# A change to a kernel

A Trainium2 kernel in raw Bass. Each change is traced through the code before it is run; then its result is given, and at the end why.

## The inputs

From the reference program:

~~~python
D_MODEL = 1024
BATCH = 1
SEQ = 512
DEPTH = 2
DEC_BATCH = 8
DEC_SEQ = 4
PAST_LEN = 1024
PAGE_SIZE = 128
HEAD_DIM = 64
SCALE = HEAD_DIM ** -0.5
ROPE_THETA = 10000.0
EPS = 1e-6
TINY = 1e-30
N_MIXERS = 2
N_A_LAYERS = (DEPTH + 1) // 2
N_B_LAYERS = DEPTH // 2
DIL_PATTERNS = ((128, 1), (512, 4), (2048, 16))
N_GROUPS_A = len(DIL_PATTERNS)
HEADS_A = 8
WIDTH_A = HEADS_A * HEAD_DIM
QKV_A = 3 * N_GROUPS_A * WIDTH_A
IN_A = QKV_A + WIDTH_A
HEADS_B = D_MODEL // HEAD_DIM
KV_HEADS_B = 4
GQA_B = HEADS_B // KV_HEADS_B
WIDTH_B = HEADS_B * HEAD_DIM
KVW_B = KV_HEADS_B * HEAD_DIM
N_KV_B = 6
CMP_LEN = 32
CMP_STRIDE = 16
CMP_RATIO = CMP_LEN // CMP_STRIDE
CMP_HIDDEN = 128
SEL_BLOCK = 64
SEL_TOPN = 16
WIN_B = 512
IN_B = WIDTH_B + N_KV_B * KVW_B + 3 * HEADS_B + WIDTH_B
BAND_QB = 128
SEL_QB = 32
kernel_name = 'hybrid_dilated_nsa_decoder_step'
_drawn_inputs = setup_inputs
def setup_inputs(seed: int = 0) -> dict:
    key = jax.random.key(seed)
    ks = jax.random.split(key, 24)
    f32 = jnp.float32
    n_pages = PAST_LEN // PAGE_SIZE
    n_used = DEC_BATCH * n_pages
    n_pool = n_used + max(1, n_used // 4)
    def nrm(k, shape, scale=1.0):
        return jax.random.normal(k, shape, f32) * scale
    inp = {}
    inp['x_prompt'] = nrm(ks[0], (BATCH, SEQ, D_MODEL))
    inp['x_sample'] = nrm(ks[1], (DEC_BATCH, DEC_SEQ, D_MODEL))
    for g, (win, _) in enumerate(DIL_PATTERNS):
        inp['cache_dil_' + str(g)] = nrm(ks[2 + g], (N_A_LAYERS, DEC_BATCH, min(win, PAST_LEN), 2, HEADS_A, HEAD_DIM))
    inp['cache_nsa_paged'] = nrm(ks[5], (N_B_LAYERS, n_pool, PAGE_SIZE, 4, KV_HEADS_B, HEAD_DIM))
    inp['cache_nsa_win'] = nrm(ks[6], (N_B_LAYERS, DEC_BATCH, min(WIN_B, PAST_LEN), 2, KV_HEADS_B, HEAD_DIM))
    inp['page_table'] = jax.random.permutation(ks[7], n_pool)[:n_used].reshape(DEC_BATCH, n_pages).astype(jnp.int32)
    inp['a_norm'] = 1.0 + nrm(ks[8], (N_A_LAYERS, D_MODEL), 0.02)
    inp['a_w_in'] = nrm(ks[9], (N_A_LAYERS, D_MODEL, IN_A), D_MODEL ** -0.5)
    inp['a_q_norm'] = 1.0 + nrm(ks[10], (N_A_LAYERS, HEAD_DIM), 0.02)
    inp['a_k_norm'] = 1.0 + nrm(ks[11], (N_A_LAYERS, HEAD_DIM), 0.02)
    inp['a_w_out'] = nrm(ks[12], (N_A_LAYERS, WIDTH_A, D_MODEL), WIDTH_A ** -0.5)
    inp['b_norm'] = 1.0 + nrm(ks[13], (N_B_LAYERS, D_MODEL), 0.02)
    inp['b_w_in'] = nrm(ks[14], (N_B_LAYERS, D_MODEL, IN_B), D_MODEL ** -0.5)
    inp['b_q_norm'] = 1.0 + nrm(ks[15], (N_B_LAYERS, HEAD_DIM), 0.02)
    inp['b_k_norm'] = 1.0 + nrm(ks[16], (N_B_LAYERS, HEAD_DIM), 0.02)
    inp['b_cmp_pe'] = nrm(ks[17], (N_B_LAYERS, 2, CMP_LEN, HEAD_DIM), 0.1)
    inp['b_cmp_w1'] = nrm(ks[18], (N_B_LAYERS, 2, CMP_LEN, HEAD_DIM, CMP_HIDDEN), (CMP_LEN * HEAD_DIM) ** -0.5)
    inp['b_cmp_w2'] = nrm(ks[19], (N_B_LAYERS, 2, CMP_HIDDEN, HEAD_DIM), CMP_HIDDEN ** -0.5)
    inp['b_w_out'] = nrm(ks[20], (N_B_LAYERS, WIDTH_B, D_MODEL), WIDTH_B ** -0.5)
    return inp
def setup_inputs(seed=0):
    import zlib
    import numpy as np
    out = dict(_drawn_inputs(seed))
    spreads = {}
    factors = {'a_norm': 2.979,
     'a_q_norm': 8.0,
     'a_k_norm': 3.877,
     'b_norm': 2.732,
     'b_q_norm': 8.0,
     'b_k_norm': 3.318,
     'b_cmp_pe': 3.858}
    for name, (base, spread) in spreads.items():
        noise = np.random.default_rng([zlib.crc32(name.encode()), seed]).standard_normal(out[name].shape)
        drawn = base * np.exp(spread * noise) if base else spread * noise
        out[name] = __import__('jax').numpy.asarray(drawn.astype(out[name].dtype))
    for name, factor in factors.items():
        out[name] = (out[name] * factor).astype(out[name].dtype)
    return out
~~~

## The kernel

This version passes the check below. Parts that the changes do not touch are left out, as marked.

~~~python
from contextlib import ExitStack, contextmanager
import numpy as np
import concourse.bass as bass
from concourse import mybir
ALU = mybir.AluOpType
ACT = mybir.ActivationFunctionType
F32 = mybir.dt.float32
I32 = mybir.dt.int32
AX = mybir.AxisListType.X
P = 128
D = 1024
SEQ = 512
NB = 8
NT = 4
NS = NB * NT
TOK = SEQ + NS
TILES = SEQ // P
DH = 64
# ... lines 19 to 21 left out
KC = D // P
PATTERNS = ((128, 1), (512, 4), (2048, 16))
HA = 8
WA = HA * DH
HB = 16
KVH = 4
# ... lines 28 to 30 left out
NPAGES = PAST // PAGE
WIN = 512
CSTRIDE = 16
# ... lines 34 to 38 left out
HID = 128
# ... lines 40 to 45 left out
def constants():
# ... lines 47 to 71 left out
    pair = np.arange(NB // 2)[None, :, None]
# ... lines 73 to 97 left out
    for t in range(TILES):
        keys = TILES * (np.arange(SEQ) % P) + np.arange(SEQ) // P
        back = TILES * np.arange(P)[:, None] + t - keys[None, :]
# ... lines 101 to 103 left out
    flat = []
    for name, a in parts.items():
        a = np.asarray(a, f).reshape(P, -1)
        where[name] = (at, at + a.shape[1])
        at += a.shape[1]
# ... lines 109 to 115 stand in the diff
    def __init__(self, nc, dram, where, ctx):
        self.nc, self.dram, self.where, self.ctx = nc, dram, where, ctx
        self.lasting = {n: ctx.enter_context(nc.semaphore(n)) for n in LASTING}
        self.stage_sems = []
        self.n_vout = 0
        self.outs = []
# ... lines 122 to 124 left out
    def lasting_sem(self, name):
        return self.lasting[name]
    def sem(self, name):
        handle = self.nc.alloc_semaphore(name=name)
        self.stage_sems.append(handle)
        return handle
# ... lines 131 to 144 left out
def load_inputs(S, sp, B, gain_rows, gains, s_gains):
    A, c = S.dram, S.dram["consts"]
    a, b = S.where["ident"]
    end = S.where["a_mask"][0]
    xp, xs = A["x_prompt"][0], A["x_sample"].rearrange("n t d -> (n t) d")
    w = A["a_w_in"][0].rearrange("(k p) e -> p k e", p=P)
    HK = KC // 2
    def x_tile(t):
        sp.dma_start(S.x[:, t, :], xp[t:SEQ:TILES, :]).then_inc(S.s_x[t], 16)
# ... lines 154 to 157 left out
    sp.dma_start(B[:, 0], w[:, 0:HK, 0:WA]).then_inc(S.lasting_sem("pa_b11"), 16)
    x_tile(1)
    sp.dma_start(B[:, 1], w[:, HK:, 0:WA]).then_inc(S.lasting_sem("pa_b21"), 16)
    x_tile(2)
    sp.dma_start(B[:, 2], w[:, 0:HK, WA:2 * WA]).then_inc(S.lasting_sem("pa_b12"), 16)
    x_tile(3)
    for j in range(4):
        sp.dma_start(S.x[j * NS:(j + 1) * NS, TILES, :], xs).then_inc(S.s_x[TILES], 16)
    sp.dma_start(B[:, 3], w[:, HK:, WA:2 * WA]).then_inc(S.lasting_sem("pa_b22"), 16)
# ... lines 167 to 170 left out
def copy_kept(S, engine, which, sequences):
    A = S.dram
    for n in sequences:
        if which == 3:
            cache, out, first, kept = A["cache_nsa_win"], A["new_win_s"], NT, WIN - NT
        else:
            win = PATTERNS[which][0]
            L = min(win, PAST)
            first = max(L + NT - win, 0)
# ... lines 180 to 184 left out
class Rows:
# ... lines 186 to 188 left out
        self.S, self.which, self.hT, self.scratch, self.banks, self.sets = S, which, hT, scratch, banks, sets
# ... lines 190 to 193 left out
        nc, S, R = self.S.nc, self.S, rows_of(t)
# ... lines 195 to 224 left out
    def small_parts(self, pool, lo, hi):
        self.S.nc.gpsimd.tensor_scalar(self.small[:, lo:hi], self.ss[:, lo:hi], EPS / D, EPS * EPS,
                                       ALU.mult, ALU.add).then_inc(self.s_small, 1)
    def all_rstd(self, pool):
        nc = self.S.nc
        nc.gpsimd.tensor_scalar(self.ms[:, :], self.ss[:, :], 1.0 / D, EPS, ALU.mult, ALU.add).then_inc(self.s_ms, 1)
# ... lines 231 to 236 left out
        for which, name in ((0, "cos"), (1, "sin")):
# ... lines 238 to 248 left out
def project_a_stage(S, hT, B, QK, V, Z, first_table):
    nc, A = S.nc, S.dram
    w = A["a_w_in"][0].rearrange("(k p) e -> p k e", p=P)
    HK = KC // 2
# ... lines 253 to 269 left out
    with ExitStack() as ctx:
# ... lines 271 to 274 left out
        first_product = sb("first_product", [P, 2, WA])
# ... lines 276 to 288 left out
        s_b11, s_b21, s_b12, s_b22 = (S.lasting_sem("pa_" + n) for n in ("b11", "b21", "b12", "b22"))
        s_gains, s_tabs, s_mixed = S.sem("pa_gains"), S.sem("pa_tabs"), S.sem("pa_mixed_table")
        s_p1, s_c11, s_smp, s_p5, s_p6, s_p7, s_p3, s_p4 = (
            S.sem("pa_" + n) for n in ("product1", "c11", "sample", "product5", "product6", "product7", "product3", "product4"))
        s_kept, s_u2, s_u3, s_c22, s_c12, s_c21 = (S.sem("pa_" + n) for n in ("product1_kept", "u2", "u3", "c22", "c12", "c21"))
        s_s3, s_s1, s_s2, s_s4 = (S.sem("pa_row_sum" + n) for n in "3124")
        s_t1, s_t2, s_t3, s_t4 = (S.sem("pa_weight_sum" + n) for n in "1234")
        s_lin, s_sq, s_ss, s_rstd, s_ms = (S.sem("pa_" + n) for n in ("lin", "sq", "ss", "rstd", "ms"))
        s_n, s_st, s_sw, s_rot, s_tr, s_ev = (S.sem("pa_" + n) for n in ("n", "st", "sw", "rot", "tr", "ev"))
        s_kout = [S.lasting_sem(f"pa_kout{i}") for i in range(4)]
        S.s_vout = S.lasting_sem("pa_vout")
# ... lines 300 to 304 left out
        T = S.banks[6:8]
        B11, B21, B12, B22 = (B[:, i] for i in range(4))
        T1 = S.x[:, 0:2, :].rearrange("p t (k e) -> p (t k) e", k=2)
        T2 = S.x[:, 2:4, :].rearrange("p t (k e) -> p (t k) e", k=2)
        T4 = T1
        top, bottom = slice(0, SEQ // 2), slice(SEQ // 2, SEQ)
        A11, A12, A21, A22 = hT[:, 0:HK, top], hT[:, HK:, top], hT[:, 0:HK, bottom], hT[:, HK:, bottom]
        S1, S2, S3, S4 = A21, rows_sum[:, 0], rows_sum[:, 1], rows_sum[:, 2]
# ... lines 313 to 319 left out
            sem = {"c11": s_c11, "s": s_smp, "c22": s_c22, "c12": s_c12, "c21": s_c21}[u.kind]
# ... lines 321 to 329 left out
        def dest(g, kv):
            win = PATTERNS[g][0]
# ... lines 332 to 338 left out
        with S.block() as block:
            @block.sync
            def _(sp):
# ... lines 342 to 367 left out
                for p in range(PAIRS_A):
                    left, right = (slice((2 * p + 2 + e) * WA, (2 * p + 3 + e) * WA) for e in range(2))
                    more = p + 1 < PAIRS_A
                    store = store_keys if p < 3 else store_values
# ... lines 372 to 403 left out
            def _(pe):
# ... lines 405 to 416 left out
                def product(bank, rows_, weights_, i, first, done):
                    for k in range(HK):
                        ins = nc.tensor.matmul(bank[:, :], rows_[:, k, i * P:(i + 1) * P], weights_[:, k, :], start=(first and k == 0),
                                               stop=(k == HK - 1), skip_group_check=True)
                    ins.then_inc(done, 1)
# ... lines 422 to 661 left out
            def _(dve):
# ... lines 663 to 709 left out
                def sums(n):
# ... lines 711 to 839 left out
        s_sc, s_m, s_e, s_tr, s_pv, s_rec, s_zr, s_zt, s_zc, s_fin, s_kept = (
            S.sem("aa_" + n) for n in ("scores", "masked", "exp", "turned", "pv", "rec", "z_weighted", "z_turned", "z_copied",
                                       "finished", "kept"))
        s_cv, s_ca = S.sem("aa_copied_by_vector"), S.sem("aa_copied_by_scalar")
        SC = [S.wide[0], S.wide[1]]
        T0, T1, T2, OB = S.banks[4:8]
# ... lines 846 to 1016 left out
    sem = S.lasting_sem(f"sa_ring{cache_slot(m)}")
# ... lines 1018 to 1025 left out
        first = kk - 1 - NT
# ... lines 1027 to 1029 left out
    nc, A = S.nc, S.dram
# ... lines 1031 to 1034 left out
    UNITS = 2 * TILES
# ... lines 1036 to 1052 left out
        s_mask, s_w = S.sem("sa_mask"), S.lasting_sem("oa_w")
# ... lines 1054 to 1057 left out
        s_mm, s_y = S.sem("oa_mm"), S.sem("oa_y")
        B = S.banks
# ... lines 1060 to 1082 left out
                        sp.dma_start(W_next[:, 0, :, :], w[:, :, 0:512]).then_inc(S.lasting_sem("pb_w0"), 16)
# ... lines 1084 to 1094 left out
                sp.dma_start(W_next[:, 1, :, :], w[:, :, 512:1024]).then_inc(S.lasting_sem("pb_w1"), 16)
# ... lines 1096 to 1273 left out
                def add(v):
                    t, half = divmod(v, 2)
                    dve.wait_ge(s_mm, v + 1)
                    dve.wait_ge(S.s_x_again, 16 * TILES)
                    xs = S.x[:, t, half * 512:half * 512 + 512]
                    nc.vector.tensor_tensor(xs, B[2 + v % 2][:, :], xs, ALU.add).then_inc(s_y, 1)
# ... lines 1280 to 1315 left out
def layer_a(S):
    nc, A = S.nc, S.dram
    with ExitStack() as ctx:
        def sb(name, shape, c=ctx):
            return c.enter_context(nc.sbuf_tensor("la_" + name, shape, F32))
        T = Unit()
        T.q = sb("s_q", [P, 3, 4, NS])
        T.z = sb("s_z", [P, P])
        hT = sb("hT", [P, KC, TOK])
        oT = hT[:, 0:4, :]
        rest = hT[:, 4:8, :].rearrange("p k r -> p (k r)")
# ... lines 1327 to 1330 left out
        T.k = rest[:, 0:12 * NS].rearrange("p (g j r) -> p g j r", g=3, j=4)
        T.v = rest[0:NS, 12 * NS:12 * NS + 3 * WA].rearrange("p (g e) -> p g e", g=3)
        with ExitStack() as inner:
            QK = sb("qk", [P, 6, 4, TOK], inner)
            V = sb("v", [P, 3, TILES + 1, WA], inner)
            Z = sb("z", [P, TILES + 1, WA], inner)
# ... lines 1337 to 1339 left out
        W_out = sb("w_out", [P, 4, D])
        sample_a_stage(S, T, oT, W_out, ring, W)
def project_b_stage(S, hT, W, QP, KT, ROWS, WINR, Z, GATES, T_rows, T_z, T, weights, pages, KC_P, VC_P, w1_sum):
    nc, A = S.nc, S.dram
    w = A["b_w_in"][0].rearrange("(k p) e -> p k e", p=P)
    NG = 3 * HB
    cols = [(0, 512), (512, 512), (1024, 512), (1536, 512), (2048, 512), (2560, NG + 256), (2816 + NG, 512), (3328 + NG, 256)]
# ... lines 1347 to 1362 left out
    with ExitStack() as ctx:
# ... lines 1364 to 1385 left out
        sample_rows, s_copied, s_x4, s_spread = Z[0:NS, 1, :], S.sem("pb_sample_copied"), S.sem("pb_sample_added"), S.sem("pb_ss_spread")
        W_last = both[:, 0:4, :].rearrange("p a b -> p (a b)").rearrange("p (k e) -> p k e", k=KC)
        s_w, s_w_last = [S.lasting_sem(f"pb_w{i}") for i in range(2)], S.lasting_sem("pb_w_last")
# ... lines 1389 to 1391 left out
        s_n, s_st, s_sw, s_pl, s_rot, s_tr, s_ev, s_v = (S.sem("pb_" + n) for n in ("n", "st", "sw", "pl", "rot", "tr", "ev", "v"))
        S.s_rows_out = S.lasting_sem("pb_rows_out")
        s_win_out, s_srows_out = S.lasting_sem("pb_win_out"), S.lasting_sem("pb_sample_rows_out")
        S.win_stored = (s_win_out, 16)
# ... lines 1396 to 1398 left out
        s_zt, s_zc, s_pet, s_petc, s_ph, s_phc, s_pht, s_pre = (
            S.sem("pp_" + n) for n in ("z_turned", "z_copied", "turned", "copied", "hidden", "hidden_copied", "hidden_turned", "hidden_done"))
# ... lines 1401 to 1404 left out
        C = Compress(S, "cp_", [2], weights, [pages], [S.lasting_sem("cp_pages0")], landed, KC_P, VC_P,
                     (S.banks[3], S.banks[4], S.banks[5]), ctx, make=later)
        hid_rows = later([2 * NS, HID])
        START = len(units) - 10
        with S.block() as block:
# ... lines 1410 to 1457 left out
                    sp.dma_start(pages[b][:, :, :], back[b, :, :, 0:512]).then_inc(S.lasting_sem("cp_pages0"), 16)
# ... lines 1459 to 1499 left out
                        pe.wait_ge(S.lasting_sem("cmp_small"), 64)
# ... lines 1501 to 1505 left out
                        pe.wait_ge(S.lasting_sem("cmp_w"), 32)
# ... lines 1507 to 1709 left out
                pool.wait_ge(S.lasting_sem("cmp_w"), 32)
# ... lines 1711 to 1714 left out
            def _(dve):
                def first(u):
# ... lines 1717 to 1792 left out
class Compress:
    def __init__(self, S, pfx, items, weights, pages, s_pg, landed, KC_T, VC, banks, ctx, head=0, extra=(None, None), make=None, fast=None):
# ... lines 1795 to 1798 left out
        self.S, self.items, self.landed, self.KC_T, self.VC = S, items, landed, KC_T, VC
# ... lines 1800 to 1806 left out
        self.pages = pages
        self.chunksT = sb("chunks_turned", [P, 2, KVH, 8, CH])
# ... lines 1809 to 1811 left out
        self.kn = sb("keys", [64, 256])
        self.s_w, self.s_pg = S.lasting_sem("cmp_w"), s_pg
# ... lines 1814 to 1827 left out
        nc, it, kv, j, a = self.S.nc, *self.tus[x]
# ... lines 1829 to 1838 left out
    def hidden(self, pe, y, quarter):
        nc, m = self.S.nc, self.m
        it, kv = divmod(y, 2)
# ... lines 1842 to 1851 left out
        for rm in range(4 * quarter, 4 * quarter + 4):
            off, mm = divmod(rm, 8)
# ... lines 1854 to 1857 left out
    def fast_products(self, pe, y, quarter):
# ... lines 1859 to 1861 left out
        for i in range(6 * quarter, 6 * quarter + 6):
            part, mm = divmod(i, 8)
# ... lines 1864 to 1877 left out
    def differences(self, pool, y):
# ... lines 1879 to 1884 left out
        for j in range(2):
            for e in range(2):
                pool.wait_ge(self.s_ev[e], 4 * y + 2 * j + 2)
            half = self.chunksT[:, y % 2, 2 * j:2 * j + 2, :, :].rearrange("p k m (q i) -> p (k m) q i", q=2)
# ... lines 1889 to 1909 left out
        it, kv = divmod(y, 2)
# ... lines 1911 to 1951 left out
        nc, it, kv, j, a = self.S.nc, *self.tus[x]
# ... lines 1953 to 1968 left out
        it, kv = divmod(y, 2)
# ... lines 1970 to 1982 left out
        it, kv = divmod(y, 2)
# ... lines 1984 to 2009 left out
        for it in range(self.nI):
# ... lines 2011 to 2043 left out
    def dve_step(self, dve, y, keys=True):
# ... lines 2045 to 2056 left out
def load_small_weights(S, sp, weights):
    A, s_w = S.dram, S.lasting_sem("cmp_small")
# ... lines 2059 to 2063 left out
def load_hidden_weights(S, sp, weights):
    A, s_w, w1 = S.dram, S.lasting_sem("cmp_w"), weights[0]
# ... lines 2066 to 2071 left out
        S.page_numbers[i] = sp.value_load(S.page_table[0:1, i:i + 1], min_val=0, max_val=S.n_pool - 1)
# ... lines 2073 to 2078 left out
def attend_b_stage(S, QP, KT, ROWS, WINR, KC_P, VC_P, GATES, Z, oT, pT_space, first_pages):
# ... lines 2080 to 2091 left out
        for which, kind in order:
# ... lines 2093 to 2116 left out
    with ExitStack() as ctx:
# ... lines 2118 to 2132 left out
        SC, TR, OB = S.banks[0:4], S.banks[4:6], S.banks[6:8]
# ... lines 2134 to 2158 left out
        with S.block() as block:
            @block.sync
            def _(sp):
# ... lines 2162 to 2165 left out
                load_cmp_pages(S, sp, 0, first_pages, S.lasting_sem("cs_pages0"))
# ... lines 2167 to 2170 left out
            def _(pe):
                ident = S.const("ident")
                def scores(b, pair):
# ... lines 2174 to 2176 left out
                    if b.cmp:
                        for k2 in range(2):
                            if b.free[k2]:
                                pe.wait_ge(s_m, b.free[k2])
# ... lines 2181 to 2187 left out
                    for u in (2 * pair, 2 * pair + 1):
                        g, k2 = heads(b, u)
# ... lines 2190 to 2245 left out
            def _(act):
                def compressed_values():
                    act.wait_ge(s_cz, 2)
                    for g in range(GQA):
                        nc.scalar.activation(WINR[g * KEYS:g * KEYS + NCMP_P, 0:KVH, g * DH:(g + 1) * DH],
                                             VC_P[0:NCMP_P, 0, :].rearrange("p (k d) -> p k d", k=KVH), ACT.Copy).then_inc(s_cv, 1)
# ... lines 2252 to 2274 left out
            def _(pool):
# ... lines 2276 to 2279 left out
                for b in steps:
# ... lines 2281 to 2288 left out
                    for u in range(4):
                        g, k2 = heads(b, u)
# ... lines 2291 to 2295 left out
            def _(dve):
# ... lines 2297 to 2300 left out
                def mask(b, pair):
                    if b.cmp and pair:
                        return
                    if b.cmp:
# ... lines 2305 to 2314 left out
                        nc.vector.tensor_tensor(cm[:, :, 0:NCMP_P], cm[:, :, 0:NCMP_P],
                                                cmx[:, :].unsqueeze(2).broadcast_to((P, 8, NCMP_P)), ALU.subtract).then_inc(s_cs, 1)
                        return
                    for u in (2 * pair, 2 * pair + 1):
# ... lines 2319 to 2322 left out
                        nc.vector.tensor_tensor_reduce(slots[i][:, 0:b.N], SC[u][:, 0:b.N], S.const("causal")[:, (TILES - 1 - b.t) * P:],
                                                       -SCALE, 3e38, ALU.add, ALU.min, low[:, i:i + 1]).then_inc(s_m, 1)
                def recips(b):
                    if b.cmp:
                        dve.wait_ge(s_ce, b.tj + 1)
                        nc.vector.tensor_reduce(cden[:, :], pc[:, :, 0:NCMP_P], AX, ALU.add).then_inc(s_cd, 1)
# ... lines 2329 to 2336 left out
                def finish(b):
                    dve.wait_ge(s_pv, b.y + 1)
                    copied(dve, z_turn[b.tj])
                    cols = oT[:, 4 * b.j:4 * b.j + 4, b.t * P:(b.t + 1) * P]
                    nc.vector.tensor_tensor(cols, OB[b.tj % 2][:, :].rearrange("p (g r) -> p g r", g=GQA), cols,
                                            ALU.mult).then_inc(s_fin, 1)
                for y in range(NY + 5):
                    if y >= 5 and steps[y - 5].last:
                        finish(steps[y - 5])
                    if 2 <= y < NY + 2:
                        recips(steps[y - 2])
                    for pair in range(2):
                        if 3 <= y < NY + 3 and (pair == 0 or not steps[y - 3].cmp):
# ... lines 2350 to 2356 stand in the diff
    WINW = WIN + NS
    NU = 12
    order = [(n2, which, j, half) for which, half in ((0, 0), (0, 1), (1, 0)) for n2 in range(2) for j in range(2)]
    QUADS = [(n2, j) for n2 in range(2) for j in range(2)]
    n_imp = NSEL_S - 3
    with ExitStack() as ctx:
        def sb(name, shape, dt=F32):
            return ctx.enter_context(nc.sbuf_tensor("sb_" + name, shape, dt))
        sel = {part: sb(f"sel_{part}", [P, 2, NPAGES, 256]) for part in ("keys", "values")}
        win = {part: sb(f"win_{part}", [P, 2, 4, 256]) for part in ("keys", "values")}
# ... lines 2367 to 2377 left out
        least_imp = sb("least", [P, 2])
# ... lines 2379 to 2381 left out
        table = sb("table", [P, NPAIR + 1])
        pTn = sb("p_new_turned", [NS, 2, P])
        s_sel, s_win = ({part: [S.sem(f"sb_{name}_{part}{n2}") for n2 in range(2)] for part in ("keys", "values")} for name in ("sel", "win"))
        m = {n: S.sem("sb_" + n) for n in ("tr", "mul", "small", "cmpT", "cmpTc", "cov", "covc", "imp", "impc", "ecmp", "esel",
                                           "ewin", "lcmp", "lsel", "lwin", "ptr", "ptc", "pv", "o", "link", "pcmp", "psel", "pwin", "msk", "oc", "ot")}
        s_ev = [S.sem("sb_copied_by_vector"), S.sem("sb_copied_by_scalar")]
        B = S.banks
        def landed(pe, it, s_pg):
            pe.wait_ge(s_pg[it % 2], 16 * NPAGES * (it // 2 + 1))
        s_pg = [S.lasting_sem("cs_pages0"), S.lasting_sem("cs_pages1")]
        HEAD = 7
        C = Compress(S, "cs_", [4] * NB, weights, pages, s_pg, landed, KC_S, VC_S, (B[5], B[6], B[7]), ctx, HEAD, (B[0], B[1]),
# ... lines 2394 to 2404 stand in the diff
            y = HEAD
            v = 0
            for pair in range(NPAIR):
                for i, phase in enumerate(phases):
                    phase(pair)
                    for _ in range(STEPS_AFTER[i]):
                        if y < C.last:
                            step(y)
                            y += 1
                    if pair == NPAIR - 1:
                        for _ in range(UNITS_AFTER[i]):
                            unit(v)
                            v += 1
            rest(v)
        behind_masks = {HEAD + 4 * pair: pair for pair in range(NPAIR) if HEAD + 4 * pair < 2 * NB}
# ... lines 2420 to 2423 left out
        new_mask = S.const("new_mask").rearrange("p (a c) -> p a c", a=NPAIR)
        with S.block() as block:
            @block.sync
            def _(sp):
                def load_cmp(n):
                    if n >= 2:
                        sp.wait_ge(C.m["tr"], 8 * (n - 1))
                    load_cmp_pages(S, sp, n, pages[n % 2], s_pg[n % 2])
                def load_output_weights():
                    sp.wait_ge(C.m["tr"], 8 * NB)
                    w = A["b_w_out"][0].rearrange("(j k g d) e -> j k d g e", j=2, k=2, g=GQA)
                    for j in (1, 0):
# ... lines 2436 to 2442 stand in the diff
                            sp.wait_ge(m["tr"], NU * (n // 2))
                        else:
                            sp.wait_ge(m["pv"], n // 2)
                    at = 0 if part == "keys" else 256
                    for pg in range(NPAGES):
                        src = cached_page(S, sp, n, pg).rearrange("o r s h d -> (o r) (s h d)")
                        sp.dma_start(sel[part][:, n % 2, pg, :], src[:, 512 + at:768 + at]).then_inc(s_sel[part][n % 2], 16)
                    rows = A["cache_nsa_win"][0, n].rearrange("(p a) s h d -> p a (s h d)", a=4)
                    sp.dma_start(win[part][:, n % 2, :, :], rows[:, :, at:at + 256]).then_inc(s_win[part][n % 2], 16)
                load_cmp(1)
                load_rows(0, "keys")
                load_cmp(2)
                load_rows(1, "keys")
# ... lines 2456 to 2458 left out
                for pair in range(NPAIR - 1):
                    if 2 * pair + 4 < NB:
                        load_cmp(2 * pair + 4)
                    load_rows(2 * pair + 2, "keys")
                    load_rows(2 * pair + 3, "keys")
                    if 2 * pair + 5 < NB:
                        load_cmp(2 * pair + 5)
                    elif 2 * pair + 5 == NB + 1:
                        load_output_weights()
                        for t in range(TILES):
# ... lines 2469 to 2480 stand in the diff
                    pair, u = divmod(x, NU)
                    n2, which, j, half = order[u]
                    if u in (0, 2):
                        pe.wait_ge(s_sel["keys"][n2], 128 * (pair + 1))
                    if u in (8, 10):
                        pe.wait_ge(s_win["keys"][n2], 16 * (pair + 1))
# ... lines 2487 to 2490 left out
                    if u == 1:
                        for e in range(2):
                            pe.wait_ge(C.s_ev[e], 4 * min(HEAD + 4 * pair, 2 * NB))
                    for c in range(4):
                        src = win["keys"][:, n2, c, :] if which else sel["keys"][:, n2, 4 * half + c, :]
                        ins = nc.tensor.transpose(B[4 + x % 2][:, c * P:(c + 1) * P], src[:, j * P:(j + 1) * P], ident)
                    ins.then_inc(m["tr"], 1)
                def multiply(x):
                    pair, u = divmod(x, NU)
                    n2, which, j, half = order[u]
# ... lines 2501 to 2510 left out
                    bank = B[2] if which else B[half]
                    nc.tensor.matmul(bank[rows, :], q, kT[x % NKT], start=True, stop=True, skip_group_check=True).then_inc(m["mul"], 1)
                def small_scores(pair):
                    for which in range(3):
                        for n2, j in QUADS:
# ... lines 2516 to 2521 left out
                            else:
                                ins = nc.tensor.matmul(B[3][rows, 64:64 + NCMP_S], q, KC_S[:, n, j, 0:NCMP_S], start=True, stop=True,
                                                       skip_group_check=True)
                    ins.then_inc(m["small"], 1)
                def scores(pair):
# ... lines 2527 to 2530 left out
                    for u in range(NU):
                        turn(NU * pair + u)
                        if u in (5, 9, 11):
                            done = u - 5 if u < 11 else 8
# ... lines 2535 to 2548 left out
                def turns(pair):
# ... lines 2550 to 2558 left out
                def output(pair):
# ... lines 2560 to 2564 left out
                    for e in range(2):
                        pe.wait_ge(s_ev[e], NU // 2 * (pair + 1))
                    for i in range(15):
                        for n2, j in QUADS:
                            n = 2 * pair + n2
                            cols = slice(64 * n2 + 32 * j, 64 * n2 + 32 * j + 32)
                            vcol = slice(j * P, (j + 1) * P)
                            if i < 8:
                                v, p = sel["values"][:, n2, i, vcol], pT[:, i, cols]
                            elif i < 12:
                                v, p = win["values"][:, n2, i - 8, vcol], pT[:, i, cols]
                            elif i < 13:
                                v, p = VC_S[0:NCMP_S, n, vcol], pcT[0:NCMP_S, 1, cols]
                            else:
                                v, p = T.v[:, i - 13, vcol], pTn[:, i - 13, cols]
                            ins = nc.tensor.matmul(B[4][cols, 0:P], p, v, start=(i == 0), stop=(i == 14), skip_group_check=True)
                    ins.then_inc(m["pv"], 1)
# ... lines 2582 to 2608 stand in the diff
                engine.wait_ge(m["tr"], x + 1)
                if x >= NKT:
                    engine.wait_ge(m["mul"], (x - NKT) // 4 * 4 + 4)
                if x % 2 == 0:
                    nc.vector.tensor_copy(kT[x % NKT], B[4][:, :]).then_inc(s_ev[0], 1)
                else:
                    nc.scalar.activation(kT[x % NKT], B[5][:, :], ACT.Copy).then_inc(s_ev[1], 1)
            @block.scalar
            def _(act):
                def load_silu(i):
                    nc.scalar.activation(table[:, i:i + 1], ident[:, 0:1], ACT.Silu)
                load_silu(NPAIR)
                def scores(pair):
# ... lines 2622 to 2638 left out
                def least(pair):
# ... lines 2640 to 2642 left out
                def step(y):
# ... lines 2644 to 2655 left out
                def turns(pair):
                    act.wait_ge(m["ptr"], pair + 1)
                    if pair:
                        act.wait_ge(m["pv"], pair)
                    nc.scalar.activation(pT[:, 4:8, :], B[1][:, :].rearrange("p (c r) -> p c r", c=4), ACT.Copy).then_inc(m["ptc"], 1)
                    nc.scalar.activation(pT[:, 8:12, :], B[2][:, :].rearrange("p (c r) -> p c r", c=4), ACT.Copy).then_inc(m["ptc"], 1)
                def rest(v):
                    act.wait_ge(s_smm, 1)
                    for j in range(4):
# ... lines 2665 to 2674 stand in the diff
                link(nc.vector.memset(bmask[:, :], 0.0))
                def lowest(src, i, sem):
                    link(nc.vector.tensor_reduce(mx[:, i:i + 1], src, AX, ALU.max))
                    nc.vector.tensor_scalar(low[:, i:i + 1], mx[:, i:i + 1], -SCALE, None, ALU.mult).then_inc(sem, 1)
                def weigh(pair, i):
                    link(nc.vector.reciprocal(rec[:, i:i + 1], den[:, i:i + 1]))
                    link(nc.vector.tensor_tensor(wt[:, i:i + 1], rec[:, i:i + 1], T.gates[:, pair, i:i + 1], ALU.mult))
                def scores(pair):
# ... lines 2683 to 2685 left out
                    for u in range(0, NU, 2):
                        evacuate(dve, NU * pair + u)
# ... lines 2688 to 2715 left out
                def least(pair):
                    dve.wait_ge(m["mul"], NU * (pair + 1))
# ... lines 2718 to 2735 left out
                def weights(pair):
# ... lines 2737 to 2739 left out
                def step(y):
# ... lines 2741 to 2750 left out
                def turns(pair):
# ... lines 2752 to 2762 left out
                def merge(pair):
                    dve.wait_ge(m["ot"], pair + 1)
                    src = B[4][:, P:2 * P].rearrange("p (n j k g t) -> p n j k g t", n=2, j=2, k=2, g=GQA)
                    for j in range(2):
                        for k2 in range(2):
                            part = slice(k2 * DH, (k2 + 1) * DH)
                            cols = slice(SEQ + 2 * pair * NT, SEQ + 2 * (pair + 1) * NT)
                            out = oT[part, 4 * j:4 * j + 4, cols].rearrange("p g (n t) -> p n g t", n=2)
# ... lines 2771 to 2791 stand in the diff
    with ExitStack() as ctx:
        def sb(name, shape, c=ctx):
            return c.enter_context(nc.sbuf_tensor("lb_" + name, shape, F32))
        oT = sb("oT", [P, KC, TOK])
        region = S.region
        W_in = region[:, :].rearrange("p (c k e) -> p c k e", c=2, k=KC)
        w1 = region[:, 0:KC * 512].rearrange("p (v r m e) -> p v r m e", v=2, r=2, m=8)
        pages0 = region[:, KC * 512:].rearrange("p (b a e) -> p b a e", b=4, a=2)
        pT = region[:, KC * 512:]
        W_out = region[:, :].rearrange("p (k e) -> p k e", k=KC)
        weights = (w1, sb("w2", [HID, 2, DH]), sb("pe_rows", [2 * CSTRIDE, P]), sb("peT", [P, 2 * CSTRIDE]),
                   sb("pe_hidden", [HID, 2]), sb("k_gains", [P, 2, DH]), sb("k_gain", [P, 1]))
        w1_sum = S.x[:, 0:2, :].rearrange("p t (m e) -> p t m e", m=8)
        second_diff = S.x[:, 2:4, :].rearrange("p t (k m i) -> p t k m i", k=KVH, m=8)
        T = Unit()
        T.q = sb("s_q", [P, 2, NB, 2, 2, GQA, NT])
        T.kT = sb("s_kT", [P, 2, 2, NS])
        T.v = sb("s_v", [NS, 2, 256])
        T.zT = sb("s_zT", [P, 2 * GQA * NS])
        T.gates = sb("s_gates", [P, NB // 2, 3])
        early = sb("qp0", [P, 2, 4, TOK])
        strips = early[:, :, :, :].rearrange("p v g r -> p v (g r)")
        pages = [[strips[:, b // 2, b % 2 * D:b % 2 * D + D].rearrange("p (a e) -> p a e", a=2) for b in range(4)],
                 [pages0[:, b] for b in range(4)]]
        with ExitStack() as inner:
            KT = sb("kT", [P, 2, 2, TOK], inner)
            ROWS = sb("rows", [P, TILES, 1024], inner)
            WINR = sb("win", [P, TILES, 512], inner)
            Z = sb("z", [P, TILES, D], inner)
            T_rows = sb("s_rows", [P, 3, P], inner)
            T_z = sb("s_z", [P, 2 * P], inner)
            GATES = sb("gates", [P, TILES + 1, 3 * HB], inner)
            QP = [early, sb("qp1", [P, 2, 4, TOK], inner)]
            KC_P = sb("kc_p", [P, 1, 2, 64], inner)
            VC_P = sb("vc_p", [64, 1, 256], inner)
            project_b_stage(S, oT, W_in, QP, KT, ROWS, WINR, Z, GATES, T_rows, T_z, T, weights, pages[1], KC_P, VC_P, w1_sum)
# ... lines 2828 to 2834 stand in the diff
        def _(sp):
            for sem, value in S.outs + [(S.s_copy, S.n_copy)]:
                if value:
                    sp.wait_ge(sem, value)
def program(nc, dram, where, n_const):
    with ExitStack() as ctx:
        S = Stage(nc, dram, where, ctx)
        S.consts = ctx.enter_context(nc.sbuf_tensor("consts", [P, n_const], F32))
        S.x = ctx.enter_context(nc.sbuf_tensor("x", [P, TILES + 1, D], F32))
        S.page_numbers = {}
        S.page_table = ctx.enter_context(nc.sbuf_tensor("page_table", [1, NB * NPAGES], I32))
        S.n_pool = dram["cache_nsa_paged"].shape[1]
        psum = ctx.enter_context(nc.psum_tensor("bank", [P, 8, 512], F32))
        S.banks = [psum[:, i, :] for i in range(8)]
        S.wide = [psum[:, 2 * i:2 * i + 2, :].rearrange("p b c -> p (b c)") for i in range(4)]
        S.region = ctx.enter_context(nc.sbuf_tensor("region", [P, 2 * KC * 512], F32))
        S.gain_cols = ctx.enter_context(nc.sbuf_tensor("norm_gain_cols", [P, 2, KC], F32))
        S.s_const, S.s_ident, S.s_gain_rows = (S.lasting_sem(n) for n in ("s_const", "s_ident", "s_gain_rows"))
        S.s_x, S.s_copy, S.s_pages = [S.lasting_sem(f"s_x{t}") for t in range(TILES + 1)], S.lasting_sem("s_copy"), S.lasting_sem("s_page_table")
        S.n_copy = 0
        S.s_spilled, S.s_x_back = S.lasting_sem("s_x_spilled"), S.lasting_sem("s_x_back")
        S.s_x_again = S.lasting_sem("s_x_again")
        dram["scratch_x"] = nc.dram_tensor("scratch_x", (SEQ, D), F32, kind="Internal").ap()
# ... lines 2858 to 2869 left out
def kernel(**inputs):
# ... lines 2871 to 2877 left out
    for name in _INS + ["consts"]:
        a = table if name == "consts" else _np.ascontiguousarray(inputs[name])
        arrays[f"in_{name}"] = a
        dram[name] = nc.dram_tensor(f"in_{name}", a.shape, _mybir.dt.from_np(a.dtype), kind="ExternalInput").ap()
    for name, shape in _OUTS:
        dram[name] = nc.dram_tensor(f"out_{name}", shape, _mybir.dt.float32, kind="ExternalOutput").ap()
    dram["scratch_gates"] = nc.dram_tensor("scratch_gates", (NS, 3 * HB), _mybir.dt.float32, kind="Internal").ap()
# ... lines 2885 to 2887 left out
~~~

## The check

Each version is built for the chip and then run in the instruction-level simulator with its race detector on. The run must end, and the outputs must be finite and agree with the reference within bounds. A version can fail by a data race, a semaphore race, a deadlock, NaN or inf, wrong values, a read of memory that it has not written, or a refusal by the build. The simulator fills memory that was never written with NaN and refuses most reads of bytes that still belong to an earlier tile.

## Change 1, to the kernel above

~~~diff
--- before.py
+++ after.py
@@ -109,7 +109,7 @@
         flat.append(a)
     return np.ascontiguousarray(np.concatenate(flat, 1)), where
 LASTING = (["s_x_spilled", "s_x_back", "s_const", "s_ident", "s_gain_rows", "aa_first_masks", "s_copy", "s_page_table", "pa_vout", "pb_rows_out", "pb_win_out", "pb_sample_rows_out", "oa_stored", "ob_stored",
-            "pa_b11", "pa_b21", "pa_b12", "pa_b22", "s_x_again", "pb_w0", "pb_w1", "pb_w_last", "cmp_w", "cmp_small", "cp_pages0", "cs_pages0", "cs_pages1", "oa_w", "ob_w"]
+            "pa_b11", "pa_b21", "pa_b12", "pa_b22", "s_x_again", "pb_w0", "pb_w1", "pb_w_last", "cmp_w", "cmp_small", "cp_pages0", "cs_pages0", "cs_pages1", "oa_w", "ob_w", "ob_w_second"]
            + [f"s_x{t}" for t in range(TILES + 1)] + [f"pa_kout{i}" for i in range(4)]
            + [f"sa_ring{i}" for i in range(8)])
 class Stage:
@@ -2350,7 +2350,7 @@
                             copy_out(dve, steps[y - 3], 2 * pair)
                         if y < NY:
                             mask(steps[y], pair)
-def sample_b_stage(S, T, KC_S, VC_S, oT, weights, pages, W_out, w1_sum, second_diff):
+def sample_b_stage(S, T, KC_S, VC_S, oT, weights, pages, W_out, w1_sum, second_diff, sums):
     nc, A = S.nc, S.dram
     NPAIR = NB // 2
     SELW = PAST + NS
@@ -2394,11 +2394,25 @@
                      fast=(w1_sum, second_diff, sb("odd_products", [P, 128])))
         STEPS_AFTER = (0, 1, 0, 1, 1, 1)
         QW = D // 4
-        UNITS = 2 * TILES
         UNITS_AFTER = (1, 0, 0, 1, 1, 0)
         rows = C.chunksT[0:NS, 0, 0:2, :, :].rearrange("p k m c -> p (k m c)")
-        s_w, s_st = S.lasting_sem("ob_w"), S.lasting_sem("ob_stored")
-        s_mm, s_y, s_smm, s_rows, s_sy = (S.sem("ob_" + n) for n in ("mm", "y", "sample_mm", "sample_rows", "sample_y"))
+        s_w, s_w2, s_st = S.lasting_sem("ob_w"), S.lasting_sem("ob_w_second"), S.lasting_sem("ob_stored")
+        s_smm, s_rows, s_sy = (S.sem("ob_" + n) for n in ("sample_mm", "sample_rows", "sample_y"))
+        s_p1, s_p2, s_p5, s_p6, s_p7, s_p3, s_p4 = (S.sem("ob_product" + n) for n in "1256734")
+        s_kept, s_pre = S.sem("ob_product1_kept"), S.sem("ob_product1_added")
+        s_c11, s_u2, s_u3, s_c22, s_c12, s_c21 = (S.sem("ob_" + n) for n in ("c11", "u2", "u3", "c22", "c12", "c21"))
+        s_t1, s_t2, s_t3, s_t4 = (S.sem("ob_weight_sum" + n) for n in "1234")
+        s_s1, s_s2, s_s3, s_s4 = (S.sem("ob_row_sum" + n) for n in "1234")
+        HK = KC // 2
+        top, bottom = slice(0, SEQ // 2), slice(SEQ // 2, SEQ)
+        A11, A12, A21, A22 = oT[:, HK:, top], oT[:, 0:HK, top], oT[:, HK:, bottom], oT[:, 0:HK, bottom]
+        B11, B12, B21, B22 = W_out[:, HK:, 0:512], W_out[:, HK:, 512:D], W_out[:, 0:HK, 0:512], W_out[:, 0:HK, 512:D]
+        T1, T2 = (space.rearrange("p (k e) -> p k e", k=HK) for space in sums)
+        T3, T4 = (sel["keys"][:, i].rearrange("p g e -> p (g e)").rearrange("p (k e) -> p k e", k=HK) for i in range(2))
+        S1 = A21
+        S2, S3, S4 = (C.chunksT[:, y, 2 * h:2 * h + 2, :, :].rearrange("p k m c -> p (k m c)").rearrange("p (k r) -> p k r", k=HK)
+                      for y, h in ((0, 1), (1, 0), (1, 1)))
+        first_product = [win["keys"][:, i, 0:2, :].rearrange("p a e -> p (a e)") for i in range(2)]
         def interleave(phases, step, unit, rest):
             for y in range(HEAD):
                 step(y)
@@ -2436,7 +2450,7 @@
                         if j == 0:
                             sp.wait_ge(C.m["hm"], 2 * NB)
                         for k2 in range(2):
-                            sp.dma_start(W_out[k2 * DH:(k2 + 1) * DH, 4 * j:4 * j + 4, :], w[j, k2]).then_inc(s_w, 16)
+                            sp.dma_start(W_out[k2 * DH:(k2 + 1) * DH, 4 * j:4 * j + 4, :], w[j, k2]).then_inc(s_w if j else s_w2, 16)
                 def load_rows(n, part):
                     if n >= 2 and n % 2 == 0:
                         if part == "keys":
@@ -2469,12 +2483,24 @@
                             sp.dma_start(S.x[:, t, :], A["scratch_x"][t * P:(t + 1) * P, :]).then_inc(S.s_x_back, 16)
                     load_rows(2 * pair + 2, "values")
                     load_rows(2 * pair + 3, "values")
+                def store(t, half):
+                    cols = slice(half * 512, (half + 1) * 512)
+                    sp.dma_start(A["y_p"][0, t * P:(t + 1) * P, cols], S.x[:, t, cols]).then_inc(s_st, 16)
+                for i in range(2):
+                    sp.wait_ge(s_c11, i + 1)
+                    store(i, 0)
                 sp.wait_ge(s_sy, 1)
                 sp.dma_start(A["y_s"].rearrange("n t d -> (n t) d"), S.x[0:NS, TILES, :]).then_inc(s_st, 16)
-                for t in range(TILES):
-                    sp.wait_ge(s_y, 2 * t + 2)
-                    sp.dma_start(A["y_p"][0, t * P:(t + 1) * P, :], S.x[:, t, :]).then_inc(s_st, 16)
-                S.outs.append((s_st, 16 * (TILES + 1)))
+                for i in range(2):
+                    sp.wait_ge(s_c22, i + 1)
+                    store(2 + i, 1)
+                for i in range(2):
+                    sp.wait_ge(s_c12, i + 1)
+                    store(i, 1)
+                for i in range(2):
+                    sp.wait_ge(s_c21, i + 1)
+                    store(2 + i, 0)
+                S.outs.append((s_st, 16 * (2 * TILES + 1)))
             @block.tensor
             def _(pe):
                 def turn(x):
@@ -2582,27 +2608,52 @@
                 def merge(pair):
                     pe.wait_ge(m["oc"], pair + 1)
                     nc.tensor.transpose(B[4][:, P:2 * P], out_rows[:, :], ident).then_inc(m["ot"], 1)
+                def product(bank, rows_, weights_, i, first, done):
+                    for k in range(HK):
+                        ins = nc.tensor.matmul(bank[:, :], rows_[:, k, i * P:(i + 1) * P], weights_[:, k, :], start=(first and k == 0),
+                                               stop=(k == HK - 1), skip_group_check=True)
+                    ins.then_inc(done, 1)
                 def unit(v):
-                    t, half = divmod(v, 2)
                     if v == 0:
-                        pe.wait_ge(s_w, 64)
+                        pe.wait_ge(s_w, 32)
                         pe.wait_ge(C.m["vc"], NB)
                         pe.wait_ge(C.m["kc"], NB)
-                    if v >= 2:
-                        pe.wait_ge(s_y, v - 1)
-                    for k in range(KC):
-                        ins = nc.tensor.matmul(B[6 + v % 2][:, :], oT[:, k, t * P:(t + 1) * P], W_out[:, k, half * 512:half * 512 + 512],
-                                               start=(k == 0), stop=(k == KC - 1))
-                    ins.then_inc(s_mm, 1)
+                        for i in range(2):
+                            product(B[6 + i], A11, B11, i, True, s_p1)
+                    elif v == 1:
+                        pe.wait_ge(s_w2, 32)
+                        for i in range(2):
+                            pe.wait_ge(s_kept, i + 1)
+                            product(B[6 + i], A12, B21, i, False, s_p2)
+                    else:
+                        pe.wait_ge(s_s1, 1)
+                        pe.wait_ge(s_t1, 1)
+                        for i in range(2):
+                            product(B[i], S1, T1, i, True, s_p5)
                 def rest(v):
+                    pe.wait_ge(s_s2, 1)
+                    pe.wait_ge(s_t2, 1)
+                    for i in range(2):
+                        product(B[2 + i], S2, T2, i, True, s_p6)
                     pe.wait_ge(m["o"], 4 * NPAIR)
                     for k in range(KC):
                         for j in range(4):
                             ins = nc.tensor.matmul(B[5][j * NS:(j + 1) * NS, 0:QW], oT[:, k, SEQ:TOK], W_out[:, k, j * QW:(j + 1) * QW],
                                                    start=(k == 0), stop=(k == KC - 1), skip_group_check=True)
                     ins.then_inc(s_smm, 1)
-                    for left in range(v, UNITS):
-                        unit(left)
+                    pe.wait_ge(s_s3, 1)
+                    pe.wait_ge(s_t3, 1)
+                    for i in range(2):
+                        pe.wait_ge(s_u2, i + 1)
+                        product(B[2 + i], S3, T3, i, False, s_p7)
+                    pe.wait_ge(s_s4, 1)
+                    for i in range(2):
+                        pe.wait_ge(s_c22, i + 1)
+                        product(B[i], S4, B22, i, False, s_p3)
+                    pe.wait_ge(s_t4, 1)
+                    for i in range(2):
+                        pe.wait_ge(s_u3, i + 1)
+                        product(B[2 + i], A22, T4, i, False, s_p4)
                 interleave((scores, lambda pair: None, lambda pair: None, turns, output, merge),
                            lambda y: (C.pe_products_first if y in behind_masks else C.pe_step)(pe, y), unit, rest)
             def evacuate(engine, x):
@@ -2665,10 +2716,32 @@
                         ins = nc.scalar.activation(rows[:, j * QW:(j + 1) * QW], B[5][j * NS:(j + 1) * NS, 0:QW], ACT.Copy)
                     ins.then_inc(s_rows, 1)
                 nothing = lambda pair: None
-                interleave((scores, least, nothing, turns, nothing, nothing), step, nothing, rest)
+                def keep_product(pair):
+                    if pair == NPAIR - 1:
+                        for i in range(2):
+                            act.wait_ge(s_p1, i + 1)
+                            nc.scalar.activation(first_product[i], B[6 + i][:, :], ACT.Copy).then_inc(s_kept, 1)
+                interleave((scores, least, keep_product, turns, nothing, nothing), step, nothing, rest)
             @block.gpsimd
             def _(pool):
                 C.pool_program(pool)
+                pool.wait_ge(C.m["tr"], 8 * NB)
+                pool.wait_ge(s_w, 32)
+                nc.gpsimd.tensor_tensor(T1, B12, B11, ALU.subtract).then_inc(s_t1, 1)
+                pool.wait_ge(C.m["hm"], 2 * NB)
+                nc.gpsimd.tensor_tensor(S3, A11, A21, ALU.subtract).then_inc(s_s3, 1)
+                nc.gpsimd.tensor_tensor(S1, A21, A22, ALU.add).then_inc(s_s1, 1)
+                pool.wait_ge(s_s1, 1)
+                nc.gpsimd.tensor_tensor(S2, S1, A11, ALU.subtract).then_inc(s_s2, 1)
+                pool.wait_ge(s_t1, 1)
+                pool.wait_ge(s_w2, 32)
+                nc.gpsimd.tensor_tensor(T2, B22, T1, ALU.subtract).then_inc(s_t2, 1)
+                pool.wait_ge(m["tr"], NU * NPAIR)
+                nc.gpsimd.tensor_tensor(T3, B22, B12, ALU.subtract).then_inc(s_t3, 1)
+                pool.wait_ge(s_s2, 1)
+                nc.gpsimd.tensor_tensor(S4, A12, S2, ALU.subtract).then_inc(s_s4, 1)
+                pool.wait_ge(s_t2, 1)
+                nc.gpsimd.tensor_tensor(T4, B21, T2, ALU.subtract).then_inc(s_t4, 1)
             @block.vector
             def _(dve):
                 link = linker(dve, m["link"])
@@ -2771,21 +2844,44 @@
                             z = T.zT[part, :].rearrange("p (j g r) -> p j g r", j=2, g=GQA)[:, j, :, 2 * pair * NT:2 * (pair + 1) * NT]
                             nc.vector.tensor_tensor(out, src[part, :, j, k2, :, :], z.rearrange("p g (n t) -> p n g t", n=2),
                                                     ALU.mult).then_inc(m["o"], 1)
-                def add(v):
-                    t, half = divmod(v, 2)
-                    dve.wait_ge(s_mm, v + 1)
-                    dve.wait_ge(S.s_x_back, 16 * TILES)
-                    xs = S.x[:, t, half * 512:half * 512 + 512]
-                    nc.vector.tensor_tensor(xs, B[6 + v % 2][:, :], xs, ALU.add).then_inc(s_y, 1)
+                def block_of_x(t, half):
+                    return S.x[:, t, half * 512:(half + 1) * 512]
                 def unit(v):
-                    if v:
-                        add(v - 1)
+                    if v == 1:
+                        dve.wait_ge(S.s_x_back, 16 * TILES)
+                        for i in range(2):
+                            dve.wait_ge(s_kept, i + 1)
+                            for xs in (block_of_x(i, 1), block_of_x(2 + i, 1), block_of_x(2 + i, 0)):
+                                nc.vector.tensor_tensor(xs, xs, first_product[i], ALU.add).then_inc(s_pre, 1)
+                    if v == 2:
+                        for i in range(2):
+                            dve.wait_ge(s_p2, i + 1)
+                            xs = block_of_x(i, 0)
+                            nc.vector.tensor_tensor(xs, B[6 + i][:, :], xs, ALU.add).then_inc(s_c11, 1)
                 def rest(v):
-                    add(v - 1)
+                    dve.wait_ge(s_pre, 6)
+                    for i in range(2):
+                        dve.wait_ge(s_p6, i + 1)
+                        xs = block_of_x(i, 1)
+                        nc.vector.tensor_tensor(xs, B[2 + i][:, :], xs, ALU.add).then_inc(s_u2, 1)
                     dve.wait_ge(s_rows, 1)
                     nc.vector.tensor_tensor(S.x[0:NS, TILES, :], rows, S.x[0:NS, TILES, :], ALU.add).then_inc(s_sy, 1)
-                    for left in range(v, UNITS):
-                        add(left)
+                    for i in range(2):
+                        dve.wait_ge(s_p7, i + 1)
+                        xs = block_of_x(2 + i, 1)
+                        nc.vector.tensor_tensor(xs, B[2 + i][:, :], xs, ALU.add).then_inc(s_u3, 1)
+                        dve.wait_ge(s_u3, i + 1)
+                        dve.wait_ge(s_p5, i + 1)
+                        nc.vector.tensor_tensor(xs, B[i][:, :], xs, ALU.add).then_inc(s_c22, 1)
+                    for i in range(2):
+                        dve.wait_ge(s_p3, i + 1)
+                        dve.wait_ge(s_u2, i + 1)
+                        xs = block_of_x(i, 1)
+                        nc.vector.tensor_tensor(xs, B[i][:, :], xs, ALU.add).then_inc(s_c12, 1)
+                    for i in range(2):
+                        dve.wait_ge(s_p4, i + 1)
+                        xs = block_of_x(2 + i, 0)
+                        nc.vector.tensor_tensor(xs, B[2 + i][:, :], xs, ALU.add).then_inc(s_c21, 1)
                 interleave((scores, least, weights, turns, output, merge), step, unit, rest)
 def layer_b(S):
     nc, A = S.nc, S.dram
@@ -2828,7 +2924,8 @@
             attend_b_stage(S, QP, KT, ROWS, WINR, KC_P, VC_P, GATES, Z, oT, pT, pages[0])
         KC_S = sb("kc_s", [P, NB, 2, 64])
         VC_S = sb("vc_s", [64, NB, 256])
-        sample_b_stage(S, T, KC_S, VC_S, oT, weights, pages, W_out, w1_sum, second_diff)
+        sample_b_stage(S, T, KC_S, VC_S, oT, weights, pages, W_out, w1_sum, second_diff,
+                       [strips[:, v, 0:4 * 512] for v in range(2)])
 def finish_stage(S):
     with S.nc.Block() as block:
         @block.sync
~~~

### Trace

1. Hunks in order.
 - `LASTING` gains `"ob_w_second"`.
 - `sample_b_stage` gains the parameter `sums`.
 - Setup drops `UNITS`, `s_mm` and `s_y`. It adds 7 product, 2 keep, 6 result and 8 sum semaphores, and views over `oT`, `W_out`, the two `strips`, `sel["keys"]`, `C.chunksT` and `win["keys"]`.
 - SP: `W_out` loads are split between `s_w` (j=1) and `s_w2` (j=0). Half-tile stores replace whole-tile stores.
 - PE: seven half-size products in banks 6/7, 0/1 and 2/3; the sample product stays in bank 5.
 - ACT: `keep_product` copies banks 6/7 into `win["keys"]`.
 - Pool: eight subtractions or additions after `C.pool_program`.
 - DVE: additions into the four blocks of `S.x`.
 - `layer_b` passes `strips[:, v, 0:4 * 512]`.

2. Algebra. With S1=A21+A22, S2=S1−A11, S3=A11−A21, S4=A12−S2, T1=B12−B11, T2=B22−T1, T3=B22−B12, T4=B21−T2, the Winograd results are C11=P1+P2, C12=P1+P6+P5+P3, C22=P1+P6+P7+P5, C21=P1+P6+P7+P4 (the plus comes from the reversed T4).
 - Code: bank 6+i holds P1, then P1+P2, added to x(i,0).
 - P1 is added beforehand to x(i,1), x(2+i,1) and x(2+i,0).
 - x(i,1) then gets P6 and P5+P3. x(2+i,1) gets P6+P7 and P5. x(2+i,0) gets P6+P7+P4.
 - All four blocks match. The K halves pair up: A11 and B11 both use `HK:`, A12 and B21 both use `0:HK`. The string "1256734" matches the order of the names it fills.

3. Weight semaphores. The loop `for j in (1, 0)` issues two DMAs per j, so `s_w` ends at 32 and `s_w2` at 32. j=1 fills `W_out[:, 4:8]`, which is `HK:`, so unit 0 and T1 need only `s_w`. P2 and T2 wait `s_w2`; T3 and T4 follow T2's wait in the Pool queue. The sample product follows unit 1 on PE. No printed wait for 64 on `s_w` remains.

4. Does T1/T2 overwrite live pages? `strips` rows hold 4*544 = 2176 elements and pages[0] uses columns 0:2048 of each strip, just what T1 and T2 take. Pool first waits `C.m["tr"], 8 * NB`, the count of all page transposes. The same count guards the refill of pages[1] with weights. Closed.

5. chunksT. `rows` has to be 1024 wide, so 2*8*CH gives CH=64, and S2, S3, S4 have 1024 = 4*256 elements each. They occupy (0,2:4), (1,0:2), (1,2:4); `rows` is (0,0:2), so nothing overlaps. Pool waits `C.m["hm"], 2 * NB` before S3. The body of `hidden` is left out, but the same count lets SP overwrite w1 and the S.x space of the fast products, hence marks the last hidden products. Pool's own differences feed those products, so the same wait covers them.

6. T3/T4 and first_product. `sel["keys"][:, i]` is 8*256 = 2048 = 4*512. Pool waits `m["tr"], NU * NPAIR` = 48, the last transpose of either key buffer. The last key loads, n=6 and 7, were waited for by those transposes. `first_product` is 2*256 = 512 wide; ACT writes after `s_p1`, which PE signals after all of `scores(3)`. The Trainium skill's TensorE page says matmuls complete in program order, so the transposes have read `win["keys"]` by then.

7. Pool hazards. S1 writes A21 in place after S3 read it, with no wait between. Could another Q7 core still read? The GPSIMD page says each core serves its own 16 partitions and starts the next instruction only after its share of the former; both operations are elementwise on the same partitions, so on the chip each core likely reads before it writes; whether the race detector accepts the pair is not shown here. Reads of results are waited: S2 on `s_s1`, T2 on `s_t1`, S4 on `s_s2`, T4 on `s_t2`. All operands are SBUF, fp32, [P,4,256] or [P,4,512]; none is PSUM. PE never reads original A21: P1 and P2 use top columns, P4 uses A22, and the sample uses SEQ:TOK.

8. Banks 6/7. Unit 0 now takes B[7] too, earlier than before. It waits `C.m["vc"]` and `C.m["kc"]` at NB, the ends of the compression that uses banks 5 to 7. Between units 0 and 1 the `turns` phase runs; its body is left out, but for earlier pairs it runs alongside the compression that owns 5 to 7, and the printed evacuations name banks 1 and 2. P2 starts with `first=False` after `s_kept`; the written bits set by P1 remain, so it accumulates.

9. Banks 0 to 3. P5 enters B[0], B[1] after `output(3)`, whose matmuls read the pT, pcT and pTn copies made from the turned banks. Its head waits are partly left out, yet that data cannot be read before those copies exist. P6 enters B[2], B[3] later still. Reuse is gated: P7 waits `s_u2`, P3 waits `s_c22`, P4 waits `s_u3`, each at i+1, after DVE's read of that same bank. P4 over P6+P7 and P3 over P5 are the sums step 2 needs. While DVE reads bank 2, PE writes 3 or 5, so no collision shows.

10. Deadlock at ACT's new wait? For pair 3 ACT runs scores, least, then `keep_product` waiting for P1. PE reaches unit 0 after `scores(3)`, needing vc and kc = 8. Seven head steps and four per pair mean steps 0 to 18 precede pair 3. If vc needed an ACT step after `turns`, then the old PE would already have waited at unit 0 before supplying `m["ptr"]` to ACT's turns: a cycle the passing version cannot have. Hence ACT's compression work is done before the new wait. PE turns do not depend on ACT beyond `least`, so unit 1 gets `s_kept`.

11. Remaining order. PE rest: P6 waits only Pool; sample waits `m["o"]` = 16, from DVE's merge(3), which precedes DVE's rest; P7 waits u2, which DVE issues before waiting `s_rows`. DVE: u2, sample, then per i u3 and c22, then c12, c21. For i=1 DVE waits the second P7, and PE gives it before waiting c22. No cycle. SP's stores c11, s_sy, c22, c12, c21 feed nobody.

12. DVE data. Unit 1 waits `S.s_x_back, 16 * TILES` and `s_kept`; six increments of `s_pre` are awaited by `dve.wait_ge(s_pre, 6)`. c22 waits `s_u3`, c12 waits `s_u2`. Unit 2's x(i,0) has no earlier write but the DMA. Each instruction has at most one PSUM input, and the SBUF pairs all start at partition 0.

13. Stores number 2+1+2+2+2 = 9, equal to `2 * TILES + 1`. Each half tile is stored after its last addition. No SBUF allocation is added. Semaphores: 47 lasting plus, in this stage, 26 in `m`, 8 load, 2 evacuation, 26 ob_ and the compression set, under the 256 on the core, of which some are reserved, provided that stage semaphores are released, as `stage_sems` suggests; that code is left out.

14. Weighing: no fault stands. The riskiest accesses are the S2 to S4 writes into chunksT, closed by `pool.wait_ge(C.m["hm"], 2 * NB)`, and ACT's wait for P1, closed by step 10. fp32 cancellation in the Winograd form adds a few roundings only, and `project_a_stage` carries the same scheme. A pass is forecast, with the left-out bodies as residual doubt.

Verdict before the run: it passes the check (chance of passing: 84 in 100).

### Result

The version passed the check. It also gave the right result on a Trainium2 chip.

## Why change 1 passed

A near version failed with a semaphore race:

~~~text
SemaphoreRace: Pool (I-13190) waits for semaphore $128 ob_w >= 32, which can be met by SP (I-10576) (incremented it to 16), SP (I-10577) (incremented it to 32) and also by SP (I-10579) (incremented it to 48), SP (I-10580) (incremented it to 64): on hardware the wait may pass after either.
~~~

From that version to this one:

~~~diff
--- before.py
+++ after.py
@@ -110,5 +110,5 @@
     return np.ascontiguousarray(np.concatenate(flat, 1)), where
 LASTING = (["s_x_spilled", "s_x_back", "s_const", "s_ident", "s_gain_rows", "aa_first_masks", "s_copy", "s_page_table", "pa_vout", "pb_rows_out", "pb_win_out", "pb_sample_rows_out", "oa_stored", "ob_stored",
-            "pa_b11", "pa_b21", "pa_b12", "pa_b22", "s_x_again", "pb_w0", "pb_w1", "pb_w_last", "cmp_w", "cmp_small", "cp_pages0", "cs_pages0", "cs_pages1", "oa_w", "ob_w"]
+            "pa_b11", "pa_b21", "pa_b12", "pa_b22", "s_x_again", "pb_w0", "pb_w1", "pb_w_last", "cmp_w", "cmp_small", "cp_pages0", "cs_pages0", "cs_pages1", "oa_w", "ob_w", "ob_w_second"]
            + [f"s_x{t}" for t in range(TILES + 1)] + [f"pa_kout{i}" for i in range(4)]
            + [f"sa_ring{i}" for i in range(8)])
@@ -2397,5 +2397,5 @@
         UNITS_AFTER = (1, 0, 0, 1, 1, 0)
         rows = C.chunksT[0:NS, 0, 0:2, :, :].rearrange("p k m c -> p (k m c)")
-        s_w, s_st = S.lasting_sem("ob_w"), S.lasting_sem("ob_stored")
+        s_w, s_w2, s_st = S.lasting_sem("ob_w"), S.lasting_sem("ob_w_second"), S.lasting_sem("ob_stored")
         s_smm, s_rows, s_sy = (S.sem("ob_" + n) for n in ("sample_mm", "sample_rows", "sample_y"))
         s_p1, s_p2, s_p5, s_p6, s_p7, s_p3, s_p4 = (S.sem("ob_product" + n) for n in "1256734")
@@ -2451,5 +2451,5 @@
                             sp.wait_ge(C.m["hm"], 2 * NB)
                         for k2 in range(2):
-                            sp.dma_start(W_out[k2 * DH:(k2 + 1) * DH, 4 * j:4 * j + 4, :], w[j, k2]).then_inc(s_w, 16)
+                            sp.dma_start(W_out[k2 * DH:(k2 + 1) * DH, 4 * j:4 * j + 4, :], w[j, k2]).then_inc(s_w if j else s_w2, 16)
                 def load_rows(n, part):
                     if n >= 2 and n % 2 == 0:
@@ -2622,5 +2622,5 @@
                             product(B[6 + i], A11, B11, i, True, s_p1)
                     elif v == 1:
-                        pe.wait_ge(s_w, 64)
+                        pe.wait_ge(s_w2, 32)
                         for i in range(2):
                             pe.wait_ge(s_kept, i + 1)
@@ -2735,5 +2735,5 @@
                 nc.gpsimd.tensor_tensor(S2, S1, A11, ALU.subtract).then_inc(s_s2, 1)
                 pool.wait_ge(s_t1, 1)
-                pool.wait_ge(s_w, 64)
+                pool.wait_ge(s_w2, 32)
                 nc.gpsimd.tensor_tensor(T2, B22, T1, ALU.subtract).then_inc(s_t2, 1)
                 pool.wait_ge(m["tr"], NU * NPAIR)
~~~

The place that could most easily have broken is the split of the `W_out` load. Pool's `pool.wait_ge(s_w, 32)` before T1, and PE's before P1, need only the j=1 half, while j=0 is loaded later, after `C.m["hm"]`. The line that keeps this right is `.then_inc(s_w if j else s_w2, 16)`: each semaphore receives exactly two increments of 16, so 32 can be reached only by the two DMAs that fill the half being read.

In the near version all four DMAs raised `s_w`. Its message says that Pool's wait for `ob_w >= 32` "can be met by" SP I-10576 and I-10577 "and also by" I-10579 and I-10580. The last two, which raise the count to 48 and 64, are the j=0 loads, since the loop issues the two j=1 loads first. Nothing printed makes SP hold them back until the first two have landed or until Pool's wait has passed.

The rule is stated by the message, and the DMA skill page supports it: two DMAs in flight that share a semaphore can fill its count before the earlier one has fully landed, since each engine posts its own part. T1 or P1 could then read unlanded weights. The waits for the j=0 half changed accordingly from `s_w, 64` to `s_w2, 32`, on PE for P2 and on Pool for T2.

The trace in hindsight. The forecast was right. Step 3 decided it: two DMAs per j, `s_w` and `s_w2` each ending at 32. It did not name the shared-count race that the split prevents.

Step 13's counts stand: `LASTING` has 30 listed names, 5 `s_x`, 4 `pa_kout` and 8 `sa_ring`, which is 47, and the `ob_` names of the stage are 3 sample, 7 product, 2 keep, 6 result and 8 sum, which is 26.

Steps 5, 8, 9, 10 and 13 rested partly on left-out bodies (`hidden`, `turns`, the head of `output`, the compression steps, semaphore release); the pass settles those doubts for the simulator, and the run on the chip gave the right result.

To carry over. When a load of several DMAs is consumed in parts, check that each partial wait's semaphore is raised only by the DMAs it stands for, or that any other DMA on it is ordered after them or after the wait; a later DMA on the same semaphore, held behind neither, can fill the count.
